# A change to a kernel

A Trainium2 kernel in Tile for eight cores. Each change is traced through the code before it is run; then its result is given, and at the end why.

## The inputs

From the reference program:

~~~python
D_MODEL = 1024
BATCH = 1
SEQ = 2048
DEPTH = 1
HEAD_DIM = 64
ATT_Q_HEADS = 6
ATT_KV_HEADS = 2
ATT_GROUP = ATT_Q_HEADS // ATT_KV_HEADS
RET_HEADS = 6
POOL_WIDTH = D_MODEL - (ATT_Q_HEADS + RET_HEADS) * HEAD_DIM
POOL_WINDOWS = (2, 4, 8, 16)
POOL_GROUPS = len(POOL_WINDOWS)
POOL_GROUP_WIDTH = POOL_WIDTH // POOL_GROUPS
WINDOW = 128
BLOCK = 128
RET_CHUNK = 128
N_BUCKETS = 32
MAX_DISTANCE = 128
D_FF = 4 * D_MODEL
RMS_EPS = 1e-6
ROPE_BASE = 10000.0
NEG_INF = -1e30
ATT_Q_W = ATT_Q_HEADS * HEAD_DIM
ATT_KV_W = ATT_KV_HEADS * HEAD_DIM
RET_W = RET_HEADS * HEAD_DIM
IN_SIZES = (ATT_Q_W, ATT_KV_W, ATT_KV_W, RET_W, RET_W, RET_W, RET_W, POOL_WIDTH)
IN_WIDTH = sum(IN_SIZES)
SPLIT_POINTS = tuple(int(v) for v in np.cumsum(IN_SIZES)[:-1])
MIX_WIDTH = ATT_Q_W + RET_W + POOL_WIDTH
kernel_name = "hybrid_swa_retention_pool_block"
_drawn_inputs = setup_float32
def setup_float32(seed: int = 0) -> dict:
    key = jax.random.key(0)
    ks = jax.random.split(key, 12)
    f32 = jnp.float32
    nrm = lambda k, s: jax.random.normal(k, s, dtype=f32)
    return {
        "x": nrm(ks[0], (BATCH, SEQ, D_MODEL)),
        "attn_norm_g": 1.0 + 0.1 * nrm(ks[1], (DEPTH, D_MODEL)),
        "w_in": nrm(ks[2], (DEPTH, D_MODEL, IN_WIDTH)) * D_MODEL ** -0.5,
        "attn_sinks": 0.5 * nrm(ks[3], (DEPTH, ATT_Q_HEADS)),
        "rel_bias": 0.5 * nrm(ks[4], (N_BUCKETS, ATT_Q_HEADS)),
        "pool_w": nrm(ks[5], (DEPTH, POOL_GROUPS, POOL_GROUP_WIDTH, POOL_GROUP_WIDTH)) * POOL_GROUP_WIDTH ** -0.5,
        "pool_scale": 1.0 + 0.1 * nrm(ks[6], (DEPTH, POOL_WIDTH)),
        "w_out": nrm(ks[7], (DEPTH, MIX_WIDTH, D_MODEL)) * MIX_WIDTH ** -0.5,
        "mlp_norm_g": 1.0 + 0.1 * nrm(ks[8], (DEPTH, D_MODEL)),
        "w_up": nrm(ks[9], (DEPTH, D_MODEL, D_FF)) * D_MODEL ** -0.5,
        "w_down": nrm(ks[10], (DEPTH, D_FF, D_MODEL)) * D_FF ** -0.5,
        "final_norm_g": 1.0 + 0.1 * nrm(ks[11], (D_MODEL,)),
    }
def setup_float32(seed=0):
    import zlib
    import numpy as np
    out = dict(_drawn_inputs(seed))
    spreads = {}
    factors = {'attn_sinks': 8.0}
    for name, (base, spread) in spreads.items():
        noise = np.random.default_rng([zlib.crc32(name.encode()), seed]).standard_normal(out[name].shape)
        drawn = base * np.exp(spread * noise) if base else spread * noise
        out[name] = __import__('jax').numpy.asarray(drawn.astype(out[name].dtype))
    for name, factor in factors.items():
        out[name] = (out[name] * factor).astype(out[name].dtype)
    return out
def setup_inputs():
    return {k: jnp.asarray(v).astype(jnp.bfloat16) for k, v in setup_float32(0).items()}
~~~

## The kernel

This version passes the check below.

~~~python
from contextlib import ExitStack
import ml_dtypes
import numpy as np
import concourse.bass as bass
from concourse.kernels.custom_comms.operand import DstId, remote_transfer
from concourse.libnrt import TRN2_NUM_CORES_PER_NODE, PhysicalAddress, get_dma_mask_from_physical, logical_to_physical_core_id
from concourse import mybir
from concourse.masks import make_identity
F32 = mybir.dt.float32
BF = mybir.dt.bfloat16
AF = mybir.ActivationFunctionType
ALU = mybir.AluOpType
AX = mybir.AxisListType
ET = mybir.EngineType
EPS = 1e-6
MASK = 8e30
GROUPS = [list(range(8))]
def _gather_routes(slot):
    phys = [logical_to_physical_core_id(lg, slot, trn_type="TRN2") for lg in range(TRN2_NUM_CORES_PER_NODE)]
    routes = {}
    for lg, ph in enumerate(phys):
        dst = phys[lg - lg % 8]
        routes[ph] = (lg % 8, dst, get_dma_mask_from_physical(ph, dst))
    total = {}
    for ph, (_, dst, mask) in routes.items():
        if ph != dst:
            total[dst] = total.get(dst, 0) + bin(mask).count("1")
    return {ph: r + (total[r[1]],) for ph, r in routes.items()}
def input_shard_spec():
    return {}
def _bf(a):
    return np.ascontiguousarray(np.asarray(a, np.float32).astype(ml_dtypes.bfloat16))
def _gammas():
    return 1.0 - 2.0 ** (-5.0 - np.arange(6, dtype=np.float64))
def _rot_table():
    inv = (1.0 / (np.float32(10000.0) ** np.linspace(0.0, 1.0, 32, dtype=np.float32))).astype(np.float32)
    ang = (np.arange(2048, dtype=np.float32)[:, None] * inv[None, :]).astype(np.float32).astype(np.float64)
    t = (np.arange(2048) % 256).astype(np.float64)[:, None] + 1.0
    g = _gammas()[None, :]
    dec = np.stack([0.125 * g ** (-t), g ** t], axis=1)
    trig = np.stack([np.cos(ang), np.sin(ang)], axis=1)
    tab = dec[:, :, None, :, None] * trig[:, None, :, None, :]
    return _bf(tab.reshape(2048, 768))
def _mask_table():
    j = np.arange(128)[:, None]
    i = np.arange(128)[None, :]
    return _bf((i >= j).astype(np.float32))
def _core_table():
    g = _gammas()
    tab = np.zeros((8, 128, 50), np.float64)
    for c in range(8):
        for p in range(3):
            for hh in range(2):
                d = g[2 * p + hh] ** (256.0 * (c - 4))
                tab[c, hh * 64:(hh + 1) * 64, p] = 1.0 / d
                tab[c, hh * 64:(hh + 1) * 64, 3 + p] = d
        tab[c, :, 6:6 + c] = 1.0
        for t, ws in enumerate(((2, 4), (8, 16))):
            for hh, w in enumerate(ws):
                n = np.arange(16) + 1.0
                cnt = np.minimum(n, w) if c == 0 else np.full(16, float(w))
                tab[c, hh * 64:(hh + 1) * 64, 14 + t * 16:30 + t * 16] = w / cnt
                tab[c, hh * 64:(hh + 1) * 64, 48 + t] = 1.0 / w
        tab[c, :, 46] = MASK if c == 0 else 0.0
        tab[c, :, 47] = 0.0 if c == 0 else 1.0
    return tab.reshape(1024, 50).astype(np.float32)
def _bucket_table():
    dist = np.arange(512) - 127
    n = np.maximum(dist, 0)
    large = 16 + (np.log(np.maximum(n, 1) / 16) / np.log(128 / 16) * 16).astype(np.int64)
    b = np.where(n < 16, n, np.minimum(large, 31))
    tab = np.zeros((33, 512), np.float32)
    ok = (dist >= 0) & (dist < 128)
    tab[b[ok], np.arange(512)[ok]] = -8.0
    tab[32, ~ok] = MASK
    return _bf(tab)
def kernel(tc, ins, outs):
    nc = tc.nc
    v, s, g, pe, sy = nc.vector, nc.scalar, nc.gpsimd, nc.tensor, nc.sync
    x, out = ins["x"], outs[0]
    w_in, w_out, w_up, w_down = ins["w_in"], ins["w_out"], ins["w_up"], ins["w_down"]
    rot_d = nc.inline_tensor(_rot_table(), name="rot_tab")
    mask_d = nc.inline_tensor(_mask_table(), name="mask_tab")
    core_d = nc.inline_tensor(_core_table(), name="core_tab")
    buck_d = nc.inline_tensor(_bucket_table(), name="buck_tab")
    skew_d = nc.dram_tensor("skew", [6, 512], BF)
    with (
        tc.sbuf_pool(name="keep", bufs=1) as keep,
        tc.psum_pool(name="ps", bufs=8) as pp,
        tc.manual_schedule(engines={ET.PE, ET.DVE, ET.Activation, ET.Pool, ET.SP}),
    ):
        def bank(shape, dt=F32):
            return pp.tile(shape, dt, name="bk", tag="bk")
        x_sb = keep.tile([128, 2, 1024], BF, name="x_sb")
        yT = keep.tile([128, 8, 256], BF, name="yT")
        x1 = keep.tile([128, 2, 1024], F32, name="x1")
        def wchunk(k, n):
            return keep.tile([128, k, n], BF, name="wch", tag="wch", bufs=13, padded_shape=[128, 4096 // n, n] if 4096 % n == 0 else None)
        ident = keep.tile([128, 128], BF, name="ident")
        cols = keep.tile([128, 18], F32, name="cols")
        epsc = keep.tile([128, 1], F32, name="epsc")
        r2 = keep.tile([128, 2], F32, name="r2")
        with tc.sbuf_pool(name="early", bufs=1) as ep, tc.sbuf_pool(name="tmp", bufs=2) as tp:
            xp = ep.tile([128, 1024], BF, name="xp")
            xT = ep.tile([128, 8, 384], BF, name="xT")
            rows = ep.tile([18, 128], BF, name="rows")
            maskt = ep.tile([128, 128], BF, name="maskt")
            tri = maskt[:]
            cot = ep.tile([128, 50], F32, name="cot")
            rot = ep.tile([128, 2, 2, 2, 192], BF, name="rot")
            brev = ep.tile([128, 6, 3, 128], BF, name="brev")
            sink = ep.tile([128, 6], BF, name="sink")
            nsink = ep.tile([128, 6], F32, name="nsink")
            pw = ep.tile([128, 2, 128], BF, name="pw")
            buck = ep.tile([33, 512], BF, name="buck")
            relb = ep.tile([33, 6], BF, name="relb")
            rvec = ep.tile([6, 512], BF, name="rvec")
            def load_in(eng, lo, hi, parts=1, between=()):
                tl = wchunk(8, hi - lo)
                kn = 8 // parts
                for c in range(parts):
                    if c:
                        between[c - 1]()
                    (eng if c == 0 else sy).dma_start(out=tl[:, c * kn:(c + 1) * kn, :], in_=w_in[0, c * kn * 128:(c + 1) * kn * 128, lo:hi].rearrange("(k p) n -> p k n", p=128))
                return tl
            def cols_of(tiles):
                def w(kt, a, b):
                    for lo, tl in tiles:
                        n = tl.shape[2]
                        if lo <= a and b <= lo + n:
                            return tl[:, kt, a - lo:b - lo]
                    raise AssertionError((a, b))
                return w
            zero = ep.tile([128, 512], BF, name="zero")
            v.memset(zero[:], 0.0)
            g.dma_start(out=relb[0:32, :], in_=ins["rel_bias"][:, :])
            g.memset(relb[32:33, :], 1.0)
            make_identity(nc, ident[:])
            regs = []
            def load_x():
                pid = sy.partition_id()
                tok0 = pid * 256
                tokp = (pid * 256 + 1920) % 2048
                regs.extend((pid, tok0, tokp))
                for b, lo, hi in ((0, 0, 512), (0, 512, 1024), (1, 0, 1024)):
                    sy.dma_start(out=x_sb[:, b, lo:hi], in_=x[0, bass.ds(tok0 + b * 128, 128), lo:hi])
            def load_small():
                s.dma_start(out=buck[:], in_=buck_d[:, :])
                s.dma_start(out=rows[0:8, :], in_=ins["attn_norm_g"][0, :].rearrange("(k p) -> k p", p=128))
                s.preload_act_table_set("natural_log_exp_and_others")
                load_x()
            w0l = load_in(s, 0, 256, 2, (load_small,))
            pid, tok0, tokp = regs
            w0 = cols_of([(0, w0l), (256, load_in(sy, 256, 512, 2, (lambda: None,)))])
            v.memset(epsc[:], EPS)
            prev = (v.partition_id() + 7) % 8
            g.dma_start(out=rows[8:16, :], in_=ins["mlp_norm_g"][0, :].rearrange("(k p) -> k p", p=128))
            g.dma_start(out=rows[16:18, :], in_=ins["pool_scale"][0, :].rearrange("(k p) -> k p", p=128))
            g.dma_start(out=sink[:], in_=ins["attn_sinks"][0, :].partition_broadcast(128))
            warm = bank([128, 512])
            def warm_up(n, w=512):
                for i in range(n):
                    pe.matmul(warm[:, 0:w], lhsT=zero[:, 0:128], rhs=zero[:, 0:w], start=True, stop=True)
            warm_up(6)
            pb = bank([6, 512])
            pe.matmul(pb[:], lhsT=relb[:], rhs=buck[:], start=True, stop=True)
            s.copy(out=rvec[:], in_=pb[:])
            sy.dma_start(out=skew_d[:, :], in_=rvec[:])
            w2k = load_in(sy, 1024, 1408, 2, (lambda: sy.dma_start(out=xp[:], in_=x[0, bass.ds(tokp, 128), :]),))
            sy.dma_start(out=cot[:], in_=core_d[bass.ds(pid * 128, 128), :])
            sy.dma_start(out=brev[:, :, 0:2, :].rearrange("p h a n -> p h (a n)"), in_=bass.AP(skew_d, 0, [[1, 128], [512, 6], [1, 256]]))
            w2 = cols_of([(0, w2k), (384, load_in(sy, 1408, 1792))])
            sy.dma_start(out=rot[:].rearrange("p b k t n -> p b (k t n)"), in_=rot_d[bass.ds(tok0, 256), :].rearrange("(b p) n -> p b n", p=128))
            w1 = cols_of([(0, load_in(sy, 512, 1024))])
            w4 = cols_of([(0, load_in(sy, 2176, 2432))])
            w3 = cols_of([(0, load_in(sy, 1792, 2176))])
            wot, wut, wdt = [], [], []
            def load_out(c):
                if c == 0:
                    wot.append(wchunk(4, 1024))
                sy.dma_start(out=wot[c][:], in_=w_out[0, c * 512:(c + 1) * 512, :].rearrange("(k p) n -> p k n", p=128))
            def load_up(c):
                sy.dma_start(out=wut[c][:], in_=w_up[0, :, c * 512:(c + 1) * 512].rearrange("(k p) n -> p k n", p=128))
            def load_down(c):
                wdt.append(wchunk(4, 1024))
                sy.dma_start(out=wdt[c][:], in_=w_down[0, c * 512:(c + 1) * 512, :].rearrange("(k p) n -> p k n", p=128))
            load_out(0)
            pc = bank([128, 18], BF)
            pe.transpose(pc[:, 0:8], rows[0:8, :], ident[0:8, 0:8])
            v.tensor_copy(out=cols[:, 0:8], in_=pc[:, 0:8])
            def x_tile(b):
                return xp[:, :] if b == 0 else x_sb[:, b - 1, :]
            ssq = ep.tile([128, 3], F32, name="ssq")
            rinv = ep.tile([128, 3], F32, name="rinv")
            nrinv = ep.tile([128, 3], F32, name="nrinv")
            lnt = ep.tile([128, 3], F32, name="lnt")
            rhl = ep.tile([128, 3, 2], BF, name="rhl")
            junk = tp.tile([128, 1024], BF, name="junk", tag="junk", bufs=1)
            def row_scale(lo, hi):
                s.activation(out=lnt[:, lo:hi], in_=ssq[:, lo:hi], func=AF.Ln, scale=1.0 / 1024, bias=epsc[:])
                s.activation(out=rinv[:, lo:hi], in_=lnt[:, lo:hi], func=AF.Exp, scale=-0.5)
            pts = {}
            def x_T(b, lo, hi):
                if (b, lo) not in pts:
                    pts[b, lo] = bank([128, hi - lo, 128], BF)
                for kt in range(lo, hi):
                    pe.transpose(pts[b, lo][:, kt - lo, :], x_tile(b)[:, kt * 128:(kt + 1) * 128], ident[:])
            def x_T_out(b, lo, hi, eng, base=None):
                p0 = lo if base is None else base
                pt = pts[b, p0]
                if eng is v:
                    v.tensor_tensor(out=xT[:, lo:hi, b * 128:(b + 1) * 128], in0=pt[:, lo - p0:hi - p0, :],
                                    in1=cols[:, lo:hi].unsqueeze(2).to_broadcast([128, hi - lo, 128]), op=ALU.mult)
                else:
                    for kt in range(lo, hi):
                        s.activation(out=xT[:, kt, b * 128:(b + 1) * 128], in_=pt[:, kt - p0, :], func=AF.Copy, scale=cols[:, kt:kt + 1])
            x_T(1, 0, 4)
            x_T(1, 4, 8)
            warm_up(1, 256)
            x_T(2, 0, 4)
            x_T(2, 4, 6)
            x_T(2, 6, 8)
            x_T_out(1, 0, 2, v)
            x_T_out(1, 2, 4, v, 0)
            x_T_out(1, 4, 8, v)
            x_T_out(2, 0, 4, v)
            x_T_out(2, 6, 8, v)
            s.activation(out=junk[:], in_=x_tile(1), func=AF.Square, accum_out=ssq[:, 1:2])
            x_T_out(2, 4, 6, s)
            s.activation(out=junk[:], in_=x_tile(2), func=AF.Square, accum_out=ssq[:, 2:3])
            row_scale(1, 3)
            wdiag = ep.tile([128, 8, 128], BF, name="wdiag")
            g.memset(pw[:], 0.0)
            for t in range(2):
                for hh in range(2):
                    g.dma_start(out=pw[hh * 64:hh * 64 + 64, t, hh * 64:hh * 64 + 64], in_=ins["pool_w"][0, 2 * t + hh, :, :])
            S_all = ep.tile([128, 8, 320], BF, name="S_all")
            coll = ExitStack()
            cc = coll.enter_context(tc.collective(replica_groups=GROUPS, shared_outs=[S_all[:]], sems=1))
            g.dma_start(out=maskt[:], in_=mask_d[:, :])
            g.tensor_tensor(out=wdiag[:], in0=ident[:].unsqueeze(1).to_broadcast([128, 8, 128]),
                            in1=cot[:, 6:14].unsqueeze(2).to_broadcast([128, 8, 128]), op=ALU.mult)
            rb = ep.tile([128, 384], F32, name="rb")
            kN = ep.tile([128, 384], BF, name="kN")
            kX = ep.tile([128, 384], BF, name="kX")
            qT = ep.tile([128, 3, 256], BF, name="qT")
            pq = [bank([128, 2, 256]), bank([128, 256])]
            def wmm(dst, w, lo, t0, t1=384, kts=range(8), first=True, last=True):
                for kt in kts:
                    pe.matmul(dst, lhsT=w(kt, lo, lo + 128), rhs=xT[:, kt, t0:t1], start=(first and kt == 0), stop=(last and kt == 7))
            prb = bank([128, 384])
            for lo in (0, 4):
                pts[0, lo] = bank([128, 4, 128], BF)
            pka = bank([128, 384])
            pk = [bank([128, 384]), None]
            def rb_split(lo, hi):
                v.tensor_copy(out=rhl[:, lo:hi, 0], in_=rinv[:, lo:hi])
                v.tensor_tensor(out=rhl[:, lo:hi, 1], in0=rinv[:, lo:hi], in1=rhl[:, lo:hi, 0], op=ALU.subtract)
            def rb_mm(b):
                for i in range(2):
                    pe.matmul(prb[:, b * 128:(b + 1) * 128], lhsT=rhl[:, b, i:i + 1].to_broadcast([128, 128]), rhs=ident[:], start=(i == 0), stop=(i == 1))
            def tokmm(ps, b, w, lo, hi, kts=range(8)):
                for kt in kts:
                    pe.matmul(ps, lhsT=xT[:, kt, b * 128:(b + 1) * 128], rhs=w(kt, lo, hi), start=(kt == 0), stop=(kt == 7))
            rb_split(1, 3)
            for half in range(2):
                for j in range(2):
                    wmm(pq[0][:, j, 0:128], w0, j * 128, 128, 256, range(4 * half, 4 * half + 4), j == 0, j == 1)
            for j in range(2):
                wmm(pq[0][:, j, 128:256], w0, j * 128, 256, 384)
            wmm(pq[1][:], w0, 256, 128)
            for b in (1, 2):
                rb_mm(b)
            s.copy(out=rb[:, 128:384], in_=prb[:, 128:384])
            wmm(pka[:, 128:384], w0, 384, 128)
            v.scalar_tensor_tensor(out=qT[:, 0:2, :], in0=pq[0][:], scalar=-1.0, in1=rb[:, 128:384].unsqueeze(1).to_broadcast([128, 2, 256]), op0=ALU.mult, op1=ALU.mult)
            v.tensor_tensor(out=kN[:, 128:384], in0=pka[:, 128:384], in1=rb[:, 128:384], op=ALU.mult)
            v.scalar_tensor_tensor(out=qT[:, 2, :], in0=pq[1][:], scalar=-1.0, in1=rb[:, 128:384], op0=ALU.mult, op1=ALU.mult)
            tokmm(pk[0][:], 1, w2, 0, 384, range(4))
            x_T(0, 0, 4)
            x_T(0, 4, 8)
            s.activation(out=junk[:], in_=x_tile(0), func=AF.Square, accum_out=ssq[:, 0:1])
            units = [(hh, b, None) for b in (1, 0) for hh in range(2)] + [(hh, None, 2) for hh in range(2)]
            members = {u: ([(p, u[1]) for p in range(2)] if u[2] is None else [(2, b) for b in range(2)]) for u in units}
            sc = {}
            def score(i, m):
                u = units[i]
                if u not in sc:
                    sc[u] = bank([128, 2, 256])
                hh = u[0]
                p, b = members[u][m]
                lo = hh * 64
                kk = kN if (2 * p + hh) // 3 == hh else kX
                pe.matmul(sc[u][:, m, :], lhsT=qT[lo:lo + 64, p, b * 128:(b + 1) * 128],
                          rhs=kk[lo:lo + 64, b * 128:b * 128 + 256], start=True, stop=True)
            def k_swap(t0, t1):
                for kv in range(2):
                    s.copy(out=kX[64 - kv * 64:128 - kv * 64, t0:t1], in_=kN[kv * 64:kv * 64 + 64, t0:t1])
            v.tensor_scalar(out=nsink[:], in0=sink[:], scalar1=-1.0, scalar2=None, op0=ALU.mult)
            row_scale(0, 1)
            k_swap(128, 384)
            rb_split(0, 1)
            g.tensor_scalar(out=nrinv[:], in0=rinv[:], scalar1=-1.0, scalar2=None, op0=ALU.mult)
            x_T_out(0, 0, 4, v)
            x_T_out(0, 4, 8, v)
            tokmm(pk[0][:], 1, w2, 0, 384, range(4, 8))
            rb_mm(0)
            s.copy(out=rb[:, 0:128], in_=prb[:, 0:128])
            for m in (1, 0):
                for i in (0, 1):
                    score(i, m)
            wmm(pka[:, 0:128], w0, 384, 0, 128)
            score(4, 1)
            score(5, 1)
            pk[1] = bank([128, 384])
            tokmm(pk[1][:], 2, w2, 0, 384)
            negm = ep.tile([128, 2, 6], F32, name="negm")
            den = ep.tile([128, 2, 6], F32, name="den")
            esk = ep.tile([128, 2, 6], F32, name="esk")
            prob = {}
            nsc = {}
            def smax(i, m):
                u = units[i]
                if u not in prob:
                    prob[u] = ep.tile([128, 2, 256], BF, name=f"prob{i}")
                p, bb = members[u][m]
                h = 2 * p + u[0]
                nsc[u, m] = tp.tile([128, 256], F32, name="nscore", tag="nscore", bufs=6)
                v.tensor_tensor_reduce(out=nsc[u, m][:].rearrange("p (a n) -> p a n", a=2), in0=sc[u][:, m, :].rearrange("p (a n) -> p a n", a=2), in1=brev[:, h, 1::-1, ::-1] if bb else brev[:, h, 2::-2, ::-1], scale=0.125, scalar=nsink[:, h:h + 1],
                                       op0=ALU.add, op1=ALU.min, accum_out=negm[:, bb, h:h + 1])
            def sexp(i, m):
                u = units[i]
                p, bb = members[u][m]
                h = 2 * p + u[0]
                s.activation(out=prob[u][:, m, :], in_=nsc[u, m][:], func=AF.Exp, scale=-1.0, bias=negm[:, bb, h:h + 1], accum_out=den[:, bb, h:h + 1])
            def softmax(i, ms=(1, 0)):
                for m in ms:
                    smax(i, m)
                    sexp(i, m)
            vR = ep.tile([128, 2, 384], BF, name="vR")
            kR = ep.tile([128, 2, 384], BF, name="kR")
            qR = ep.tile([128, 2, 384], BF, name="qR")
            kRT = ep.tile([128, 3, 256], BF, name="kRT")
            qRT = ep.tile([128, 3, 256], BF, name="qRT")
            vA = ep.tile([128, 2, 128], BF, name="vA")
            mine = ep.tile([128, 320], BF, name="mine")
            def rotary(ps, b, which, dst):
                ta = tp.tile([128, 384], BF, name="rota", tag="rota")
                tb = tp.tile([128, 384], BF, name="rotb", tag="rotb")
                pv = ps.rearrange("p (a two) -> p a two", two=2)
                tav, tbv, dv = (t_.rearrange("p (a two) -> p a two", two=2) for t_ in (ta[:], tb[:], dst))
                cosv = rot[:, b, which, 0, :].unsqueeze(2).to_broadcast([128, 192, 2])
                v.scalar_tensor_tensor(out=tav, in0=pv, scalar=rinv[:, b + 1:b + 2], in1=cosv, op0=ALU.mult, op1=ALU.mult)
                for e in range(2):
                    v.scalar_tensor_tensor(out=tbv[:, :, e], in0=pv[:, :, 1 - e], scalar=rinv[:, b + 1:b + 2], in1=rot[:, b, which, 1, :], op0=ALU.mult, op1=ALU.mult)
                g.tensor_tensor(out=dv[:, :, 0], in0=tav[:, :, 0], in1=tbv[:, :, 0], op=ALU.subtract)
                g.tensor_tensor(out=dv[:, :, 1], in0=tav[:, :, 1], in1=tbv[:, :, 1], op=ALU.add)
            smax(0, 1)
            smax(0, 0)
            v.tensor_tensor(out=kN[:, 0:128], in0=pka[:, 0:128], in1=rb[:, 0:128], op=ALU.mult)
            sexp(0, 1)
            k_swap(0, 128)
            sexp(0, 0)
            softmax(1)
            softmax(4, (1,))
            softmax(5, (1,))
            v.tensor_scalar(out=brev[:, :, 2, :], in0=brev[:, :, 1, :], scalar1=cot[:, 46:47], scalar2=None, op0=ALU.add)
            for i, m in ((2, 1), (3, 1), (2, 0), (3, 0), (5, 0), (4, 0)):
                score(i, m)
            softmax(4, (0,))
            rotary(pk[0][:], 0, 0, kR[:, 0, :])
            softmax(5, (0,))
            rotary(pk[1][:], 1, 0, kR[:, 1, :])
            for b in range(2):
                pv_ = bank([128, 384])
                tokmm(pv_[:], b + 1, w2, 384, 768)
                s.activation(out=vR[:, b, :], in_=pv_[:], func=AF.Copy, scale=rinv[:, b + 1:b + 2])
                softmax(2 + b)
            u_ = ep.tile([128, 2, 272], BF, name="u_")
            s2 = ep.tile([128, 2, 272], F32, name="s2")
            s4 = ep.tile([128, 272], F32, name="s4")
            s8 = ep.tile([128, 272], F32, name="s8")
            win = ep.tile([128, 2, 256], F32, name="win")
            pooled = ep.tile([128, 2, 256], BF, name="pooled")
            def vq(b, mid=lambda: None):
                pvq = bank([128, 512])
                tokmm(pvq[:], b + 1, w1, 0, 512)
                s.activation(out=mine[:, 192:320] if b else vA[:, 1, :], in_=pvq[:, 0:128], func=AF.Copy, scale=rinv[:, b + 1:b + 2])
                mid()
                rotary(pvq[:, 128:512], b, 1, qR[:, b, :])
            pT = {}
            def prob_T(u, eng):
                pt = bank([128, 2, 2, 128], BF)
                for m in range(2):
                    for jb in range(2):
                        pe.transpose(pt[:, m, jb, :], prob[u][:, m, jb * 128:(jb + 1) * 128], ident[:])
                t_ = ep.tile([128, 2, 2, 128], BF, name=f"pT{units.index(u)}")
                if eng is s:
                    s.copy(out=t_[:], in_=pt[:])
                else:
                    v.tensor_copy(out=t_[:], in_=pt[:])
                pT[u] = t_
            def rT(src, dst, b, eng):
                pt = bank([128, 3, 128], BF)
                for p in range(3):
                    pe.transpose(pt[:, p, :], src[:, b, p * 128:(p + 1) * 128], ident[:])
                if eng is s:
                    s.copy(out=dst[:, :, b * 128:(b + 1) * 128], in_=pt[:])
                else:
                    v.tensor_copy(out=dst[:, :, b * 128:(b + 1) * 128], in_=pt[:])
            gz = ep.tile([128, 2, 384], BF, name="gz")
            gn = ep.tile([128, 2, 384], F32, name="gn")
            pg = [None, None]
            def gate_in(b):
                pg[b] = bank([128, 384])
                tokmm(pg[b][:], b + 1, w3, 0, 384)
                v.tensor_scalar(out=gn[:, b, :], in0=pg[b][:], scalar1=nrinv[:, b + 1:b + 2], scalar2=40.0, op0=ALU.mult, op1=ALU.min)
            def gate_act(b, i):
                if i == 0:
                    s.activation(out=gn[:, b, :], in_=gn[:, b, :], func=AF.Exp)
                elif i == 1:
                    s.activation(out=gn[:, b, :], in_=gn[:, b, :], func=AF.Ln, bias=1.0)
                else:
                    s.activation(out=gn[:, b, :], in_=gn[:, b, :], func=AF.Exp, scale=-1.0)
            def gate_out(b):
                v.scalar_tensor_tensor(out=gz[:, b, :], in0=pg[b][:], scalar=rinv[:, b + 1:b + 2], in1=gn[:, b, :], op0=ALU.mult, op1=ALU.mult)
            y = ep.tile([128, 2, 768], BF, name="y")
            st_ = ep.tile([128, 6, 384], BF, name="st_")
            pss = {}
            def inner_mm(p, j, t0):
                for hh in range(2):
                    lo = hh * 64
                    if (p, hh) not in pss:
                        pss[p, hh] = bank([128, 384])
                    c = 256 if j else t0
                    pe.matmul(pss[p, hh][:, c:c + 128], lhsT=kRT[lo:lo + 64, p, j * 128:(j + 1) * 128], rhs=qRT[lo:lo + 64, p, t0:t0 + 128], start=True, stop=True)
            def inner(p):
                inner_mm(p, 0, 128)
                inner_mm(p, 1, 128)
                for hh in range(2):
                    h = 2 * p + hh
                    dst = st_[:, h, :].rearrange("p (a n) -> p a n", a=3)
                    src = pss[p, hh][:].rearrange("p (a n) -> p a n", a=3)
                    v.tensor_tensor(out=dst[:, 0:3:2, :], in0=src[:, 0:3:2, :], in1=tri.unsqueeze(1).to_broadcast([128, 2, 128]), op=ALU.mult)
                    s.copy(out=dst[:, 1, :], in_=src[:, 1, :])
            def att_out(b):
                po = bank([128, 6, 64])
                for u in units:
                    hh, ub, h2 = u
                    if h2 is None and ub != b:
                        continue
                    for m in range(2):
                        p, bb = members[u][m]
                        if bb != b:
                            continue
                        h = 2 * p + hh
                        for jb in range(2):
                            pe.matmul(po[:, h, :], lhsT=pT[u][:, m, jb, :], rhs=(vA[:, b + jb, (h // 3) * 64:(h // 3) * 64 + 64] if b + jb < 2 else mine[:, 192 + (h // 3) * 64:256 + (h // 3) * 64]), start=(jb == 0), stop=(jb == 1))
                v.tensor_tensor(out=y[:, b, 0:384].rearrange("p (h d) -> p h d", h=6), in0=po[:],
                                in1=den[:, b, :].unsqueeze(2).to_broadcast([128, 6, 64]), op=ALU.mult)
            def y_T(b, part, eng):
                pt = bank([128, 3, 128], BF)
                for p in range(3):
                    c = part * 384 + p * 128
                    pe.transpose(pt[:, p, :], y[:, b, c:c + 128], ident[:])
                dst = yT[:, part * 3:part * 3 + 3, b * 128:(b + 1) * 128]
                if eng is s:
                    s.copy(out=dst, in_=pt[:])
                else:
                    v.tensor_copy(out=dst, in_=pt[:])
            sq = [ep.tile([128, 6, 64], F32, name=f"sq{b}") for b in range(2)]
            ms = ep.tile([128, 2, 6], F32, name="ms")
            rpo = {}
            def ret_mm(b):
                po = rpo[b] = bank([128, 6, 64])
                for p in range(3):
                    pe.matmul(po[:, 2 * p:2 * p + 2, :].rearrange("p a b -> p (a b)"), lhsT=qRT[:, p, b * 128:(b + 1) * 128], rhs=Rb[:, p, :], start=True, stop=False)
                    for h in (2 * p, 2 * p + 1):
                        for jb in range(b + 1):
                            c = 256 if (b, jb) == (1, 1) else b * 128
                            pe.matmul(po[:, h, :], lhsT=st_[:, h, c:c + 128], rhs=vR[:, jb, h * 64:h * 64 + 64], start=False, stop=(jb == b and h % 2 == 1))
            def ret_sq(b):
                s.activation(out=sq[b][:], in_=rpo[b][:], func=AF.Square)
                v.tensor_reduce(out=ms[:, b, :], in_=sq[b][:], axis=AX.X, op=ALU.add)
            def ret_ms(b):
                s.activation(out=ms[:, b, :], in_=ms[:, b, :], func=AF.Ln, scale=1.0 / 64, bias=epsc[:])
                s.activation(out=ms[:, b, :], in_=ms[:, b, :], func=AF.Exp, scale=-0.5)
            def ret_gate(b):
                v.tensor_tensor(out=y[:, b, 384:768], in0=y[:, b, 384:768], in1=gz[:, b, :], op=ALU.mult)
            def ret_scale(b, gate=True):
                v.tensor_tensor(out=y[:, b, 384:768].rearrange("p (h d) -> p h d", h=6), in0=rpo[b][:], in1=ms[:, b, :].unsqueeze(2).to_broadcast([128, 6, 64]), op=ALU.mult)
                if gate:
                    ret_gate(b)
            ph = {}
            def proj(b, n, kts, last):
                if (b, n) not in ph:
                    ph[b, n] = bank([128, 512])
                for i, kt in enumerate(kts):
                    pe.matmul(ph[b, n][:], lhsT=yT[:, kt, b * 128:(b + 1) * 128], rhs=wot[kt // 4][:, kt % 4, n * 512:(n + 1) * 512],
                              start=(i == 0 and not last), stop=(last and i == len(kts) - 1))
            prob_T(units[0], s)
            prob_T(units[1], v)
            prob_T(units[4], s)
            prob_T(units[5], v)
            vq(0)
            pu = bank([128, 3, 128])
            for p in range(3):
                for b in range(2):
                    pe.matmul(pu[:, p, :], lhsT=kR[:, b, p * 128:(p + 1) * 128], rhs=vR[:, b, p * 128:(p + 1) * 128], start=(b == 0), stop=(b == 1))
            for hh in range(2):
                lo = hh * 64
                v.tensor_tensor(out=mine[lo:lo + 64, 0:192].rearrange("p (a b) -> p a b", a=3), in0=pu[lo:lo + 64, :, lo:lo + 64], in1=cot[lo:lo + 64, 0:3].unsqueeze(2).to_broadcast([64, 3, 64]), op=ALU.mult)
            inc = []
            def send():
                inc.append(cc.remote_dma_broadcast_einops(S_all[:], mine[:], remote_sem=cc.sems[0], repeat="R p f -> S p R f"))
                wot.append(wchunk(4, 1024))
                g.memset(wot[1][0:1, 0, 0:1], 0.0)
                load_out(1)
                for c in range(8):
                    wut.append(wchunk(8, 512))
                    load_up(c)
                for c in range(8):
                    load_down(c)
            pc = bank([128, 18], BF)
            pe.transpose(pc[:], rows[:], ident[0:18, 0:18])
            v.tensor_copy(out=cols[:, 8:18], in_=pc[:, 8:18])
            Rb = ep.tile([128, 3, 128], BF, name="Rb")
            g.memset(Rb[:], 0.0)
            prob_T(units[2], s)
            prob_T(units[3], s)
            v.tensor_tensor(out=esk[:], in0=negm[:], in1=nsink[:].unsqueeze(1).to_broadcast([128, 2, 6]), op=ALU.subtract)
            s.activation(out=esk[:], in_=esk[:], func=AF.Exp)
            vq(1, send)
            v.tensor_tensor(out=den[:], in0=den[:], in1=esk[:], op=ALU.add)
            v.reciprocal(out=den[:], in_=den[:])
            cc.wait_inc(cc.sems[0], inc[0], acquire=[S_all[:]])
            coll.close()
            rT(kR, kRT, 0, s)
            rT(kR, kRT, 1, s)
            for t in range(2):
                pup = bank([128, 272])
                wmm(pup[:], w4, t * 128, 112)
                v.tensor_tensor(out=u_[:, t, :], in0=pup[:], in1=rb[:, 112:384], op=ALU.mult)
            g.tensor_scalar(out=u_[:, :, 0:16], in0=u_[:, :, 0:16], scalar1=cot[:, 47:48], scalar2=None, op0=ALU.mult)
            g.tensor_tensor(out=s2[:, :, 1:272], in0=u_[:, :, 1:272], in1=u_[:, :, 0:271], op=ALU.add)
            g.tensor_tensor(out=s4[:, 3:272], in0=s2[:, 1, 3:272], in1=s2[:, 1, 1:270], op=ALU.add)
            g.tensor_tensor(out=win[64:128, 0, :], in0=s2[64:128, 0, 16:272], in1=s2[64:128, 0, 14:270], op=ALU.add)
            g.tensor_tensor(out=win[0:64, 1, :], in0=s4[0:64, 16:272], in1=s4[0:64, 12:268], op=ALU.add)
            g.tensor_tensor(out=s8[64:128, 7:272], in0=s4[64:128, 7:272], in1=s4[64:128, 3:268], op=ALU.add)
            g.tensor_tensor(out=win[64:128, 1, :], in0=s8[64:128, 16:272], in1=s8[64:128, 8:264], op=ALU.add)
            g.tensor_copy(out=win[0:64, 0, :], in_=s2[0:64, 0, 16:272])
            g.tensor_tensor(out=win[:, :, 0:16], in0=win[:, :, 0:16], in1=cot[:, 14:46].rearrange("p (t n) -> p t n", t=2), op=ALU.mult)
            g.tensor_tensor(out=win[:], in0=win[:], in1=cot[:, 48:50].unsqueeze(2).to_broadcast([128, 2, 256]), op=ALU.mult)
            g.tensor_tensor(out=pooled[:], in0=win[:], in1=u_[:, :, 16:272], op=ALU.subtract)
            rT(qR, qRT, 0, v)
            rT(qR, qRT, 1, s)
            att_out(1)
            for p in range(3):
                inner_mm(p, 0, 0)
            for p in range(3):
                inner(p)
                if p == 1:
                    v.tensor_copy(out=vA[:, 0, :], in_=S_all[:, bass.ds(prev, 1), 192:320].rearrange("p a f -> p (a f)"))
            gate_in(0)
            att_out(0)
            pR = bank([128, 3, 64])
            for r in range(7):
                pe.matmul(pR[:].rearrange("p a b -> p (a b)"), lhsT=wdiag[:, r, :], rhs=S_all[:, r, 0:192], start=(r == 0), stop=(r == 6))
            for hh in range(2):
                lo = hh * 64
                v.tensor_tensor(out=Rb[lo:lo + 64, :, lo:lo + 64], in0=pR[lo:lo + 64, :, :], in1=cot[lo:lo + 64, 3:6].unsqueeze(2).to_broadcast([64, 3, 64]), op=ALU.mult)
            for i in range(3):
                gate_act(0, i)
            y_T(1, 0, v)
            gate_in(1)
            y_T(0, 0, v)
            ret_mm(0)
            ret_mm(1)
            ret_sq(0)
            gate_out(0)
            ret_sq(1)
            ret_ms(0)
            gate_act(1, 0)
            ret_ms(1)
            gate_act(1, 1)
            gate_act(1, 2)
            ret_scale(0)
            ret_scale(1, False)
            for n in range(2):
                proj(0, n, (0, 1, 2), False)
            proj(1, 0, (0, 1, 2), False)
            pm = bank([128, 2, 256])
            for t in range(2):
                pe.matmul(pm[:, t, :], lhsT=pw[:, t, :], rhs=pooled[:, t, :], start=True, stop=True)
            v.tensor_tensor(out=yT[:, 6:8, :], in0=pm[:], in1=cols[:, 16:18].unsqueeze(2).to_broadcast([128, 2, 256]), op=ALU.mult)
            gate_out(1)
            ret_gate(1)
            y_T(0, 1, s)
            proj(1, 1, (0, 1, 2), False)
            proj(0, 0, (6, 7, 3, 4, 5), True)
            y_T(1, 1, v)
        with tc.sbuf_pool(name="late", bufs=1, reuse_waits="tile") as lp:
            x1b = lp.tile([128, 2, 1024], BF, name="x1b", tag="x1b")
            x1T = lp.tile([128, 8, 256], BF, name="x1T", tag="x1T")
            aT = lp.tile([128, 32, 256], BF, name="aT")
            ss2 = lp.tile([128, 2], F32, name="ss2")
            junk2 = lp.tile([128, 1024], BF, name="junk2")
            pieces = ((0, 128, 1), (128, 64, 2), (192, 32, 4), (224, 32, 4))
            got = [lp.tile([128, 8, 1024 // ng], BF, name=f"got{i}") for i, (_, _, ng) in enumerate(pieces)]
            gfc = {ng: lp.tile([128, 1024 // ng], BF, name=f"gf{ng}") for ng in (1, 2, 4)}
            pair = {ng: lp.tile([128, 128], F32, name=f"pair{ng}") for ng in (4,)}
            last = len(pieces) - 1
            x1c = {i: lp.tile([128, 1024 // pieces[i][2]], F32, name=f"x1c{i}") for i in range(1, last)}
            rr2 = lp.tile([128, 2], F32, name="rr2")
            r2c = lp.tile([128, 4], F32, name="r2c")
            lr2c = lp.tile([128, 4], F32, name="lr2c")
            for ng in (1, 2, 4):
                m, w = 128 // ng, 1024 // ng
                for q in range(ng):
                    g.dma_start(out=gfc[ng][q * m:q * m + m, :], in_=ins["final_norm_g"][q * w:(q + 1) * w].partition_broadcast(m))
            for ng in (4,):
                m = 128 // ng
                for q in range(ng):
                    g.tensor_scalar(out=pair[ng][q * m:q * m + m, :].rearrange("p (a b) -> p a b", a=ng),
                                    in0=ident[q * m:q * m + m, q * m:q * m + m].unsqueeze(1).to_broadcast([m, ng, m]),
                                    scalar1=1.0 / 1024, scalar2=None, op0=ALU.mult)
            def x1_T(b, n):
                pt = bank([128, 4, 128], BF)
                for k in range(4):
                    kt = n * 4 + k
                    pe.transpose(pt[:, k, :], x1b[:, b, kt * 128:(kt + 1) * 128], ident[:])
                v.tensor_tensor(out=x1T[:, n * 4:n * 4 + 2, b * 128:(b + 1) * 128], in0=pt[:, 0:2, :],
                                in1=cols[:, 8 + n * 4:10 + n * 4].unsqueeze(2).to_broadcast([128, 2, 128]), op=ALU.mult)
                for k in range(2, 4):
                    kt = n * 4 + k
                    s.activation(out=x1T[:, kt, b * 128:(b + 1) * 128], in_=pt[:, k, :], func=AF.Copy, scale=cols[:, 8 + kt:9 + kt])
            def x1_out(b, n):
                sl = slice(n * 512, (n + 1) * 512)
                v.tensor_tensor(out=x1b[:, b, sl], in0=ph[b, n][:], in1=x_sb[:, b, sl], op=ALU.add)
            def x1_full(b, n):
                sl = slice(n * 512, (n + 1) * 512)
                v.tensor_tensor(out=x1[:, b, sl], in0=ph[b, n][:], in1=x_sb[:, b, sl], op=ALU.add)
            for i, (b, n) in enumerate(((0, 0), (0, 1), (1, 0), (1, 1))):
                if i:
                    proj(b, n, (6, 7, 3, 4, 5), True)
                x1_out(b, n)
                if i in (1, 2):
                    x1_T(0, i - 1)
                if i:
                    x1_full(*((0, 0), (0, 1), (1, 0))[i - 1])
            def up(pz, t2, t0, t1):
                for t in range(2):
                    c = (t2 * 2 + t) * 128
                    for kt in range(8):
                        pe.matmul(pz[:, t, t0:t1], lhsT=wut[c // 512][:, kt, c % 512:c % 512 + 128], rhs=x1T[:, kt, t0:t1], start=(kt == 0), stop=(kt == 7))
            def relu2(pz, t2):
                rl = lp.tile([128, 2, 256], F32, name="rl", tag="rl", bufs=3)
                s.activation(out=rl[:], in_=pz[:], func=AF.Relu)
                v.tensor_tensor(out=aT[:, t2 * 2:t2 * 2 + 2, :], in0=pz[:], in1=rl[:], op=ALU.mult)
            pzs = [bank([128, 2, 256]) for _ in range(3)]
            up(pzs[0], 0, 0, 128)
            x1_T(1, 0)
            up(pzs[1], 1, 0, 128)
            x1_T(1, 1)
            x1_full(1, 1)
            up(pzs[2], 2, 0, 128)
            for b in range(2):
                s.activation(out=junk2[:], in_=x1[:, b, :], func=AF.Square, accum_out=ss2[:, b:b + 1])
            for t2 in range(3):
                up(pzs[t2], t2, 128, 256)
                relu2(pzs[t2], t2)
            v.tensor_scalar(out=rr2[:], in0=ss2[:], scalar1=1.0 / 1024, scalar2=EPS, op0=ALU.mult, op1=ALU.add)
            v.reciprocal(out=r2[:], in_=rr2[:])
            for t2 in range(3, 16):
                pz = bank([128, 2, 256])
                up(pz, t2, 0, 256)
                relu2(pz, t2)
            for i, (t0, m, ng) in enumerate(pieces):
                w = 1024 // ng
                for q in range(ng if i else 0):
                    p0, b = t0 % 128, t0 // 128
                    if i < last:
                        g.tensor_copy(out=x1c[i][q * m:q * m + m, :], in_=x1[p0:p0 + m, b, q * w:(q + 1) * w])
                    g.tensor_copy(out=r2c[q * m:q * m + m, i:i + 1], in_=r2[p0:p0 + m, b:b + 1])
            x1p = lp.tile([128, 2, 1024], BF, name="x1p", tag="x1T")
            g.tensor_scalar(out=x1[:, 1, :], in0=x1[:, 1, :], scalar1=rr2[:, 1:2], scalar2=None, op0=ALU.mult)
            g.tensor_copy(out=x1p[:, 0, :], in_=x1[:, 1, :])
            g.tensor_tensor(out=x1p[:, 1, :], in0=x1[:, 1, :], in1=x1p[:, 0, :], op=ALU.subtract)
            s.activation(out=lr2c[:, last:last + 1], in_=r2c[:, last:last + 1], func=AF.Ln)
            obs = [lp.tile([128, 1024 // ng], BF, name=f"ob{i}") for i, (_, _, ng) in enumerate(pieces)]
            st3 = [lp.tile([128, 4], F32, name=f"st{i}") for i in range(len(pieces))]
            tgs = [lp.tile([128, 1024 // ng], F32, name=f"tg{i}") for i, (_, _, ng) in enumerate(pieces)]
            def down(i, mid=None):
                t0, m, ng = pieces[i]
                w = 1024 // ng
                if i == 0:
                    pds = [bank([128, 512]), bank([128, 512])]
                else:
                    pds = [bank([128, w])]
                for k2 in range(2 if i == last else 0):
                    for n in range(ng):
                        pe.matmul(pds[0][n * m:n * m + m, :], lhsT=ident[:, t0 - 128:t0 - 128 + m], rhs=x1p[:, k2, n * w:(n + 1) * w], start=(k2 == 0), stop=False)
                for kt in range(32):
                    if kt == 14 and mid is not None:
                        mid()
                    for n in range(max(ng, 2)):
                        o = pds[n][:] if i == 0 else pds[0][n * m:n * m + m, :]
                        ww = 512 if i == 0 else w
                        pe.matmul(o, lhsT=aT[:, kt, t0:t0 + m], rhs=wdt[kt // 4][:, kt % 4, n * ww:(n + 1) * ww], start=(i != last and kt == 0), stop=(kt == 31))
                if i == last:
                    s.activation(out=junk2[:, 0:w], in_=pds[0][:], func=AF.Square, scale=r2c[:, i:i + 1], accum_out=st3[i][:, 0:1])
                    v.tensor_tensor(out=tgs[i][:], in0=pds[0][:], in1=gfc[ng][:], op=ALU.mult)
                    return
                if i == 0:
                    x2 = lp.tile([128, 1024], F32, name="x2", tag="x1b")
                else:
                    x2 = lp.tile([128, w], F32, name=f"x2{i}", tag="x2", bufs=1, padded_shape=[128, 512])
                for n, pd in enumerate(pds):
                    sl = slice(n * 512, (n + 1) * 512) if i == 0 else slice(0, w)
                    xin = x1[:, 0, sl] if i == 0 else x1c[i][:]
                    v.scalar_tensor_tensor(out=x2[:, sl], in0=pd[:], scalar=r2[:, 0:1] if i == 0 else r2c[:, i:i + 1], in1=xin, op0=ALU.mult, op1=ALU.add)
                    s.activation(out=junk2[:, sl], in_=x2[:, sl], func=AF.Square, accum_out=st3[i][:, n:n + 1])
                    v.tensor_tensor(out=tgs[i][:, sl], in0=x2[:, sl], in1=gfc[ng][:, sl], op=ALU.mult)
            swp = [lp.tile([128, 4], F32, name=f"swp{i}") for i in range(len(pieces))]
            def scale(i):
                t0, m, ng = pieces[i]
                st = st3[i]
                if i == 0:
                    v.tensor_tensor(out=st[:, 2:3], in0=st[:, 0:1], in1=st[:, 1:2], op=ALU.add)
                    s.activation(out=st[:, 2:3], in_=st[:, 2:3], func=AF.Ln, scale=1.0 / 1024, bias=epsc[:])
                elif i < last:
                    for d in range(1, ng):
                        for q in range(ng):
                            o = (q + d) % ng * m
                            v.tensor_copy(out=swp[i][q * m:q * m + m, d - 1:d], in_=st[o:o + m, 0:1])
                    for d in range(1, ng):
                        v.tensor_tensor(out=st[:, 1:2], in0=st[:, 0:1] if d == 1 else st[:, 1:2], in1=swp[i][:, d - 1:d], op=ALU.add)
                    s.activation(out=st[:, 2:3], in_=st[:, 1:2], func=AF.Ln, scale=1.0 / 1024, bias=epsc[:])
                else:
                    pn = bank([128, 2])
                    pe.matmul(pn[:, 0:1], lhsT=pair[ng][:], rhs=st[:, 0:1], start=True, stop=True)
                    s.activation(out=st[:, 2:3], in_=pn[:, 0:1], func=AF.Ln, bias=epsc[:])
                s.activation(out=st[:, 3:4], in_=st[:, 2:3], func=AF.Exp, scale=-0.5, bias=lr2c[:, i:i + 1] if i == last else 0.0)
                h = 512 // ng
                v.tensor_scalar(out=obs[i][:, 0:h], in0=tgs[i][:, 0:h], scalar1=st[:, 3:4], scalar2=None, op0=ALU.mult)
                s.activation(out=obs[i][:, h:2 * h], in_=tgs[i][:, h:2 * h], func=AF.Copy, scale=st[:, 3:4])
            down(0)
            scale(0)
            down(1)
            down(2, lambda: scale(1))
            down(3, lambda: scale(2))
            scale(3)
            routes = [_gather_routes(slot) for slot in range(2)]
            with tc.collective(replica_groups=GROUPS, shared_outs=[t_[:] for t_ in got], sems=len(pieces)) as cc:
                for arm in tc.SwitchCoreId([ET.Pool, ET.SP], n=256):
                    rank, dst, mask, total = routes[arm.node_id_4 & 1][arm.pa.phys]
                    pa = PhysicalAddress.from_phys(dst)
                    if rank == 0:
                        cc.wait_entry_barrier(synchronizes=[t_[:] for t_ in got])
                    for i, (t0, m, ng) in enumerate(pieces):
                        if rank == 0 and i < last:
                            g.tensor_copy(out=got[i][:, 0, :], in_=obs[i][:])
                        elif rank:
                            cc.remote_dma_fused([remote_transfer(dst_ids=[DstId(rid=pa.rid, pnc=pa.pnc)], dma_engine_mask=mask,
                                                                 remote_sem=cc.sems[i].sem, src=obs[i][:], dst=got[i][:, rank, :])])
                        if rank == 0:
                            r0 = 1 if i == last else 0
                            ov = out[0, :, :].rearrange("(r t) (q w) -> q t r w", r=8, q=ng)[:, t0:t0 + m]
                            if r0:
                                sy.dma_start(out=ov[:, :, 0, :], in_=obs[i][:])
                            cc.wait_inc(cc.sems[i], total, acquire=[got[i][:]])
                            for q in range(ng):
                                sy.dma_start(out=ov[q, :, r0:8, :], in_=got[i][q * m:q * m + m, r0:8, :])
~~~

## The check

Each version is built for the chip and then run in the instruction-level simulator with its race detector on. The run must end, and the outputs must be finite and agree with the reference within bounds. A version can fail by a data race, a semaphore race, a deadlock, NaN or inf, wrong values, a read of memory that it has not written, or a refusal by the build. The simulator fills memory that was never written with NaN and refuses most reads of bytes that still belong to an earlier tile. Tile gives a tile its slot at its first write; tiles of one tag take their slots in the order in which the code first writes them, while other ready work may be reordered; a deadlock over slots is found when the kernel is built. The race detector takes semaphore waits and drains, with what follows from them, as order. Queue order serves between TensorE's matmuls and transposes, except in the row-tile case below; on another engine it does not order a compute instruction's write after an earlier compute instruction's read, whatever the distance. It also counts as data races, when nothing orders them, two engines on one PSUM bank and 32-partition quadrant, reads included; two matmuls from different row tiles of one tiling mode into one bank and quadrant; and two Pool instructions in which different Q7 cores both read or both write the same 16 partitions, the cores being counted from each operand's start partition. A wait on an engine's compute instruction covers its earlier compute instructions. Most reads of SBUF or PSUM bytes last written under another tensor's name are refused, padding included.

## Change 1, to the kernel above

~~~diff
--- before.py
+++ after.py
@@ -606,7 +606,7 @@
             ss2 = lp.tile([128, 2], F32, name="ss2")
             junk2 = lp.tile([128, 1024], BF, name="junk2")
             pieces = ((0, 128, 1), (128, 64, 2), (192, 32, 4), (224, 32, 4))
-            got = [lp.tile([128, 8, 1024 // ng], BF, name=f"got{i}") for i, (_, _, ng) in enumerate(pieces)]
+            got = [lp.tile([128, 8, 1024 // ng] if i < len(pieces) - 1 else [32, 8, 1024], BF, name=f"got{i}") for i, (_, _, ng) in enumerate(pieces)]
             gfc = {ng: lp.tile([128, 1024 // ng], BF, name=f"gf{ng}") for ng in (1, 2, 4)}
             pair = {ng: lp.tile([128, 128], F32, name=f"pair{ng}") for ng in (4,)}
             last = len(pieces) - 1
@@ -761,13 +761,18 @@
                         if rank == 0 and i < last:
                             g.tensor_copy(out=got[i][:, 0, :], in_=obs[i][:])
                         elif rank:
-                            cc.remote_dma_fused([remote_transfer(dst_ids=[DstId(rid=pa.rid, pnc=pa.pnc)], dma_engine_mask=mask,
-                                                                 remote_sem=cc.sems[i].sem, src=obs[i][:], dst=got[i][:, rank, :])])
+                            w = 1024 // ng
+                            spans = [(obs[i][:], got[i][:, rank, :])] if i < last else [(obs[i][q * m:q * m + m, :], got[i][:, rank, q * w:(q + 1) * w]) for q in range(ng)]
+                            for a, b in spans:
+                                cc.remote_dma_fused([remote_transfer(dst_ids=[DstId(rid=pa.rid, pnc=pa.pnc)], dma_engine_mask=mask,
+                                                                 remote_sem=cc.sems[i].sem, src=a, dst=b)])
                         if rank == 0:
                             r0 = 1 if i == last else 0
                             ov = out[0, :, :].rearrange("(r t) (q w) -> q t r w", r=8, q=ng)[:, t0:t0 + m]
                             if r0:
                                 sy.dma_start(out=ov[:, :, 0, :], in_=obs[i][:])
-                            cc.wait_inc(cc.sems[i], total, acquire=[got[i][:]])
-                            for q in range(ng):
-                                sy.dma_start(out=ov[q, :, r0:8, :], in_=got[i][q * m:q * m + m, r0:8, :])
+                            cc.wait_inc(cc.sems[i], total * (ng if i == last else 1), acquire=[got[i][:]])
+                            if r0:
+                                sy.dma_start(out=out[0, :, :].rearrange("(r t) n -> t r n", r=8)[t0:t0 + m, r0:8, :], in_=got[i][:, r0:8, :])
+                            for q in range(0 if r0 else ng):
+                                sy.dma_start(out=ov[q], in_=got[i][q * m:q * m + m, :, :])
~~~

### Trace

**Step 1. The diff, hunk by hunk.**
- Hunk 1, in pool `late`: `got[3]` goes from `[128, 8, 256]` BF to `[32, 8, 1024]` BF. `got[0..2]` keep `[128, 8, 1024]`, `[128, 8, 512]`, `[128, 8, 256]`.
- Hunk 2, sender arm: piece 3 now makes four remote transfers per rank, from `obs[3][q*32:q*32+32, :]` to `got[3][:, rank, q*256:(q+1)*256]`, all raising `cc.sems[3]`. Pieces 0 to 2 make one each.
- Hunk 2, receiver arm: the wait on `cc.sems[3]` becomes `total * 4`; one store of `got[3][:, 1:8, :]` replaces four. Pieces 0 to 2 store `ov[q]` from `got[i][q*m:q*m+m, :, :]`.

**Step 2. Bytes of the new `got[3]`.** Before, a partition held 8 × 256 × 2 = 4096 bytes. Now it holds 8 × 1024 × 2 = 16384 bytes. Using only 32 partitions saves nothing, because the allocator reserves a tile's bytes on all 128 partitions. Growth is 12288 bytes per partition. Is there room? The sum has to be formed.

**Step 3. Pool `keep`, in bytes per partition, open throughout (small tiles padded to 32 bytes).**
- `x_sb` 4096, `yT` 4096, `x1` 8192: 16384.
- `wch`: 13 slots × 4096 elements × 2 = 106496.
- `ident` 256, `cols` 72 padded to 96, `epsc` 32, `r2` 32: 416.
- Total: 123296.

**Step 4. Pool `late`, after the change.** `early` and `tmp` have closed, so only `keep` lies beside it.
- `x1b` with `x2` under its tag: 4096. `x1T` with `x1p` under its tag: 4096. Running 8192.
- `aT` 32 × 256 × 2 = 16384. Running 24576.
- `ss2` 32, `junk2` 2048. Running 26656.
- `got`: 16384 + 8192 + 4096 + 16384 = 45056. Running 71712.
- `gfc`: 2048 + 1024 + 512 = 3584. Running 75296.
- `pair[4]` 512, `x1c` 2048 + 1024 = 3072. Running 78880.
- `rr2`, `r2c`, `lr2c`: 96. Running 78976.
- `rl`: 3 × 2048 = 6144. Running 85120.
- `obs`: 2048 + 1024 + 512 + 512 = 4096. Running 89216.
- `st3`: 4 × 32 = 128. Running 89344.
- `tgs`: 4096 + 2048 + 1024 + 1024 = 8192. Running 97536.
- tag `x2`, padded to 512 F32: 2048. Running 99584.
- `swp`: 128. Total 99712.

`keep` + `late` = 223008 bytes. Before the change it was 210720.

**Step 5. Which limit applies?** The Trainium skill's page "SBUF — State Buffer" gives 224 KiB active per partition on trn2 and about 208 KiB usable once the 16 KiB for software DMA descriptors is set aside: 212992 bytes. The kernel issues many DMAs from `g`, so that carveout is in use. The old late total fits with 2272 bytes to spare; the new one exceeds it by 10016.

The early phase offers a cross-check on the limit:
- `xp`, `xT`, `rows`, `maskt`, `cot`, `rot`, `brev`: 16608.
- `sink`, `nsink`, `pw`, `buck`, `relb`, `rvec`, `zero`: 3680. Running 20288.
- `ssq`, `rinv`, `nrinv`, `lnt`, `rhl`, `junk`: 2208. Running 22496.
- `wdiag`, `S_all`, `rb`, `kN`, `kX`, `qT`: 11776. Running 34272.
- `negm`, `den`, `esk`, six `prob`, six `nscore`: 12480. Running 46752.
- `vR`, `kR`, `qR`, `kRT`, `qRT`, `vA`, `mine`, `rota`, `rotb`: 11904. Running 58656.
- `u_`, `s2`, `s4`, `s8`, `win`, `pooled`: 8512. Running 67168.
- six `pT`, `gz`, `gn`, `y`, `st_`, two `sq`, `ms`, `Rb`: 22336. Total 89504.

With `keep` that is 212800, which is 192 bytes under 212992. Both phases of the passing code sit just below 208 KiB, which agrees with that limit.

**Step 6. Can sharing inside `late` absorb the excess?** Slots are shared only by tag. `got0` to `got3` have distinct names and no tag argument in common, each with `bufs=1`. The other tiles large enough to matter, `aT` and the weight slots, carry other tags, and `wch` belongs to `keep`. `reuse_waits="tile"` concerns waits on space taken over from the closed pools; nothing printed makes it merge tags inside `late`. No overlap is found, so the excess stands.

**Step 7. Sender.** For q = 0 the source is `obs[3][0:32, :]`, shape [32, 256], and the destination is `got[3][:, rank, 0:256]`, also [32, 256]. For q = 3 they are partitions 96 to 127 and columns 768 to 1023. Shapes agree, and every source starts on dim 0. The four destinations are disjoint from each other and between ranks. DMA may move data across partitions. Whether `remote_dma_fused` restricts offsets between source and destination cannot be seen in the printed lines.

**Step 8. Wait count.** `total` adds the set mask bits over seven senders, and one transfer each meets it for pieces 0 to 2. Piece 3 sends four per rank, so `total * ng` with ng = 4 is the sum of all increments; no smaller subset reaches it. Each piece has its own semaphore, so increments for another piece cannot help meet the wait.

**Step 9. Receiver stores.** For piece 3, `t0` = 224 and m = 32. The view `"(r t) n -> t r n"` sliced to `[224:256, 1:8, :]` is [32, 7, 1024], matching `got[3][:, 1:8, :]`. Column q*256 + j came from partition q*32 + t of `obs[3]`, which is the layout the old `ov` used. Row slot 0 of `got[3]` is never written and never read; rank 0's part goes straight from `obs[3]`. For pieces 0 to 2, `ov[q]` is [m, 8, w], with all eight ranks written. Values agree.

**Step 10. Weighing.** The gather logic closes: shapes, counts and addresses match. The space does not: `keep` plus `late` needs 223008 bytes against 212992. That is met at build time, on every schedule, before any simulation. The remaining doubt is whether the builder's limit is really the 208 KiB figure. The forecast is a refusal for lack of SBUF space.

Verdict before the run: the build refuses it (chance of passing: 7 in 100).

### Result

The version was refused by the build.

~~~text
ValueError: Not enough space for pool "late" with 97.375 kb per partition, max_allocated=0 in MemoryType.SB. There was 87.4375 kb per partition left
Pool allocated at kernel.py:720
~~~

## Trying a fix

Steps 4 to 6 found this fault: the 99712 bytes of step 4 are the message's 97.375 kb for pool "late", against 87.4375 kb (89536 bytes) left. The repair must share 10176 bytes with dead tiles: `got[1]` in `wch` saves 8192, the small `x2` tiles under `x1b` save 2048.

~~~diff
--- before.py
+++ after.py
@@ -607,5 +607,5 @@
             junk2 = lp.tile([128, 1024], BF, name="junk2")
             pieces = ((0, 128, 1), (128, 64, 2), (192, 32, 4), (224, 32, 4))
-            got = [lp.tile([128, 8, 1024 // ng] if i < len(pieces) - 1 else [32, 8, 1024], BF, name=f"got{i}") for i, (_, _, ng) in enumerate(pieces)]
+            got = [wchunk(8, 512) if i == 1 else lp.tile([128, 8, 1024 // ng] if i < len(pieces) - 1 else [32, 8, 1024], BF, name=f"got{i}") for i, (_, _, ng) in enumerate(pieces)]
             gfc = {ng: lp.tile([128, 1024 // ng], BF, name=f"gf{ng}") for ng in (1, 2, 4)}
             pair = {ng: lp.tile([128, 128], F32, name=f"pair{ng}") for ng in (4,)}
@@ -715,5 +715,5 @@
                     x2 = lp.tile([128, 1024], F32, name="x2", tag="x1b")
                 else:
-                    x2 = lp.tile([128, w], F32, name=f"x2{i}", tag="x2", bufs=1, padded_shape=[128, 512])
+                    x2 = lp.tile([128, w], F32, name=f"x2{i}", tag="x1b", bufs=1, padded_shape=[128, 512])
                 for n, pd in enumerate(pds):
                     sl = slice(n * 512, (n + 1) * 512) if i == 0 else slice(0, w)
@@ -751,4 +751,5 @@
             down(3, lambda: scale(2))
             scale(3)
+            g.memset(got[1][0:1, 0, 0:1], 0.0)
             routes = [_gather_routes(slot) for slot in range(2)]
             with tc.collective(replica_groups=GROUPS, shared_outs=[t_[:] for t_ in got], sems=len(pieces)) as cc:
~~~

The pool now needs 89472 bytes, 87.375 kb, which leaves 64. `got[1]` is the 26th `wch` tile, so it should follow `wut[3]`, dead before the gather; the memset takes the slot before the collective opens and touches only rank 0's part. The `x2` tiles follow one another in program order. The risks are a shared tile as a remote destination, and a hidden fault in the four transfers, three of them from other partitions. Chance of passing: 72 in 100.

The patched version passed the check.

The patch cures the fault: the four transfers, the fourfold count and the merged store stay, and piece 3's values passed in the simulator; the patched version was not run on a chip. "must share" is too strong: another saving of 10176 bytes would also do. The small tile `x21` of piece 1 now takes its slot after the readers of piece 0's `x2`, which already lay under `x1b`, and `got[1]` waits for its slot's earlier readers. The memset was not tested alone and is not proven necessary.

## Why change 1 failed

The deciding rule is that a pool must fit the bytes left per partition, and the message applies it while the kernel is built. The Trainium skill's page "SBUF — State Buffer" gives the background: 224 KiB less 16 KiB of descriptor scratch. Before the change these lines were protected by `[128, 8, 1024 // ng]`, which held `late` to 87424 bytes, 2112 under the space left.

On a chip. The build refuses this version, so no program exists and nothing reaches a chip.

The trace in hindsight. The forecast was right, and step 4's total decided it. Step 5 is false where it says "2272 bytes to spare" and "exceeds it by 10016": with 89536 bytes left the figures are 2112 and 10176. Its "Both phases" sit under a limit of 212992, but with `keep` at 123296 the effective limit is 212832, so `early` and `tmp` together have at most 32 bytes of room, not 192. Step 10 repeats the 212992. The missing 160 bytes are likely reserved somewhere not printed.

Step 6 sets `wch` aside because it belongs to `keep`. That pool is still open in the late phase, and a `wch` slot has the 8192 bytes of `got[1]`, which the patched version uses.

The passing run answers step 7's open question for these transfers: `remote_dma_fused` accepts sources that start at partitions 32, 64 and 96 with a destination at partition 0. It also bears out the count of step 8 and the stores of step 9.

To carry over. When a tile is reshaped to fewer partitions with a longer row, recount its bytes per partition and the whole pool against the space left, because unused partitions free nothing.
